# A change to a kernel

A Trainium2 kernel in Tile for eight cores. Each change is traced through the code before it is run; then its result is given, and at the end why.

## The inputs

From the reference program:

~~~python
D_MODEL = 1024
BATCH = 1
SEQ = 512
DEPTH = 1
DEC_BATCH = 1
DEC_SEQ = 1024
PAST_LEN = 128
GRID_W = 64
N_Q_HEADS = 16
N_KV_HEADS = 4
HEAD_DIM = 64
Q_BLOCK = 128
ROPE_THETA = 10000.0
AXIS_DIM = HEAD_DIM // 2
Q_WIDTH = N_Q_HEADS * HEAD_DIM
KV_WIDTH = N_KV_HEADS * HEAD_DIM
SSM_WIDTH = 512
SSM_GROUP = 16
N_SSM_GROUPS = SSM_WIDTH // SSM_GROUP
SSM_STATE = 64
N_DIRECTIONS = 2
STEP_MIN = 1e-3
STEP_MAX = 1e-1
D_FF = 4 * D_MODEL
EPS = 1e-6
IN_WIDTH = Q_WIDTH + 2 * KV_WIDTH + SSM_WIDTH + 2 * D_MODEL
SPLIT_POINTS = (
    Q_WIDTH,
    Q_WIDTH + KV_WIDTH,
    Q_WIDTH + 2 * KV_WIDTH,
    Q_WIDTH + 2 * KV_WIDTH + SSM_WIDTH,
    Q_WIDTH + 2 * KV_WIDTH + SSM_WIDTH + D_MODEL,
)
kernel_name = "hybrid_gated_s5_axial_gqa_encoder"
~~~

The reference program's inputs, by name, type and shape, before any split over the cores:

~~~text
x_prompt: bfloat16 [1, 512, 1024]
x_sample: bfloat16 [1, 1024, 1024]
norm_mix: bfloat16 [1, 1024]
w_in: bfloat16 [1, 1024, 4096]
q_norm: bfloat16 [1, 64]
k_norm: bfloat16 [1, 64]
w_attn_proj: bfloat16 [1, 1024, 1024]
ssm_lambda_re: bfloat16 [1, 2, 32, 64]
ssm_lambda_im: bfloat16 [1, 2, 32, 64]
ssm_log_step: bfloat16 [1, 2, 32]
ssm_b_re: bfloat16 [1, 2, 32, 64, 16]
ssm_b_im: bfloat16 [1, 2, 32, 64, 16]
ssm_c_re: bfloat16 [1, 2, 32, 16, 64]
ssm_c_im: bfloat16 [1, 2, 32, 16, 64]
ssm_d: bfloat16 [1, 512]
w_glu_a: bfloat16 [1, 512, 1024]
w_glu_b: bfloat16 [1, 512, 1024]
w_out: bfloat16 [1, 1024, 1024]
norm_mlp: bfloat16 [1, 1024]
w_ff1: bfloat16 [1, 1024, 4096]
w_ff2: bfloat16 [1, 4096, 1024]
~~~

## The kernel

This version passes the check below. Parts that the changes do not touch are left out, as marked.

~~~python
import numpy as np
import ml_dtypes
import concourse.bass as bass
from concourse import mybir
from concourse.alu_op_type import AluOpType as A
ACT = mybir.ActivationFunctionType
BF = mybir.dt.bfloat16
F32 = mybir.dt.float32
FH = mybir.dt.float16
AX = mybir.AxisListType.X
PI = float(np.pi)
TWO_PI = float(2 * np.pi)
EPS = 1e-6
GROUP = [list(range(8))]
DBG = False
def input_shard_spec():
    c = ("core_a", "core_b", "hbm")
    return {
        "ssm_lambda_re": (None, None, c, None),
        "ssm_lambda_im": (None, None, c, None),
        "ssm_log_step": (None, None, c),
        "ssm_b_re": (None, None, c, None, None),
        "ssm_b_im": (None, None, c, None, None),
        "ssm_c_re": (None, None, c, None, None),
        "ssm_c_im": (None, None, c, None, None),
        "ssm_d": (None, c),
    }
def _tables():
# ... lines 29 to 34 left out
    inv = 10000.0 ** (-np.arange(0, 32, 2, dtype=np.float64) / 32)
    ang = np.concatenate([(tok // 64)[..., None] * inv, (tok % 64)[..., None] * inv], -1)
    rope = np.concatenate([np.cos(ang).reshape(128, -1), np.sin(ang).reshape(128, -1)], 1).astype(np.float16)
    mag = np.zeros((128, 19))
# ... lines 39 to 46 left out
    nu = np.tile(np.arange(128), (128, 1))
    small = np.concatenate([mag, an, nu], 1).astype(np.float32)
    ident = np.eye(128)
    id16 = np.tile(np.eye(16), (8, 1))
    par = np.stack([np.arange(128) % 2 == 0, np.arange(128) % 2 == 1], 1).astype(np.float64)
    bfc = np.concatenate([ident, 2 * ident, np.ones((128, 128)), id16, par, np.tile(np.eye(128)[:, :16], (1, 8))], 1).astype(ml_dtypes.bfloat16)
    return rope, small, bfc
def kernel(tc, ins, outs):
    nc = tc.nc
    V, S, G, T = nc.vector, nc.scalar, nc.gpsimd, nc.tensor
# ... lines 57 to 61 left out
    def dump(name, ap):
        if DBG:
            d = nc.dram_tensor("dbg_" + name, list(ap.shape), ap.dtype)
            nc.sync.dma_start(out=d[:], in_=ap)
    w_in = ins["w_in"][0].rearrange("(k p) f -> p k f", p=128)
    x_s = ins["x_sample"][0].rearrange("(n t) d -> n t d", t=8)
# ... lines 68 to 75 left out
    def PA():
        return pa.tile([128, 2, 512], F32, name="psa")
    def PB():
        return pb.tile([128, 512], F32, name="psb")
    def PBH(dt=BF):
        return pb.tile([128, 1024], dt, name="psb")
# ... lines 82 to 84 left out
    qs = ExitStack()
    qp = qs.enter_context(tc.sbuf_pool(name="qp", bufs=1))
    pq3 = qs.enter_context(tc.sbuf_pool(name="pq3", bufs=3))
    wq = qp.tile([128, 8, 320], BF, name="wq")
    gT = keep.tile([128, 16], BF, name="gT")
    cb = keep.tile([128, 530], BF, name="cb")
    ident, ident2, ones = cb[:, 0:128], cb[:, 128:256], cb[:, 256:384]
    id16, par, rep = cb[:, 384:400], cb[:, 400:402], cb[:, 402:530]
    sm = pool.tile([128, 166], F32, name="sm")
    prm = pool.tile([128, 12], BF, name="prm")
    bri = pool.tile([128, 2, 4, 16], BF, name="bri")
    cn = pool.tile([64, 2, 128], BF, name="cn")
    dcol = pool.tile([16, 4], BF, name="dcol")
    gqk = pool.tile([128, 128], BF, name="gqk")
    rp = pool.tile([128, 2, 12, 32], FH, name="rp")
    xTt = [wts.tile([128, 4096], BF, name="w") for _ in range(3)]
    xTv = [t[:].rearrange("p (t k n) -> p t k n", t=4, k=8) for t in xTt]
    x_pt = ins["x_prompt"][0].rearrange("(p j) d -> p j d", j=4)
    xo_s = keep.tile([128, 1024], BF, name="xo_s")
    xo_p = keep.tile([128, 1024], BF, name="xo_p")
    ncd = es.enter_context(nc.allow_non_contiguous_dma(reason="parameter columns"))
    for j in range(2):
        nc.sync.dma_start_transpose(out=xTv[2][:, j], in_=x_pt[:, j, :])
    pid = nc.sync.partition_id()
    nc.scalar.dma_start(out=wq[:, :, 0:128], in_=w_in[:, :, bass.ds(pid_a * 128, 128)])
    nc.scalar.dma_start(out=wq[:, :, 128:192], in_=w_in[:, :, bass.ds((pid_a // 2) * 64 + 1024, 64)])
    nc.scalar.dma_start(out=wq[:, :, 192:256], in_=w_in[:, :, bass.ds((pid_a // 2) * 64 + 1280, 64)])
    nc.scalar.dma_start(out=wq[:, :, 256:320], in_=w_in[:, :, bass.ds(pid_a * 64 + 1536, 64)])
    nc.sync.dma_start(out=xo_s[:], in_=x_s[:, bass.ds(pid, 1), :])
    nc.sync.dma_start(out=xo_p[:], in_=x_p[:, bass.ds(pid, 1), :].broadcast_to([64, 2, 1024]))
    S.preload_act_table_set("natural_log_exp_and_others")
    nc.sync.dma_start(out=rp[:], in_=rope_d[:].rearrange("p (a t d) -> p a t d", a=2, t=12))
    for j in range(2, 4):
        nc.sync.dma_start_transpose(out=xTv[2][:, j], in_=x_pt[:, j, :])
    nc.gpsimd.dma_start(out=gT[:, 0:8], in_=ins["norm_mix"][0].rearrange("(k p) -> p k", p=128))
    nc.gpsimd.dma_start(out=gqk[:, 0:64], in_=ins["q_norm"][0].partition_broadcast(128))
    nc.gpsimd.dma_start(out=gqk[:, 64:128], in_=ins["k_norm"][0].partition_broadcast(128))
    nc.gpsimd.dma_start(out=cb[:], in_=bfc_d[:])
    for d in range(2):
        r = slice(64 * d, 64 * d + 64)
        nc.gpsimd.dma_start(out=prm[r, 8:12], in_=ins["ssm_log_step"][0, d].partition_broadcast(64))
        nc.gpsimd.dma_start(out=prm[r, 4:8], in_=ins["ssm_lambda_im"][0, d].rearrange("g p -> p g"))
        nc.gpsimd.dma_start(out=prm[r, 0:4], in_=ins["ssm_lambda_re"][0, d].rearrange("g p -> p g"))
    nc.gpsimd.dma_start(out=sm[:], in_=small_d[:])
    gTf = keep.tile([128, 16], F32, name="gTf")
    xn_own = keep.tile([128, 8, 192], FH, name="xn_own")
    yx = keep.tile([128, 4, 192], BF, name="yx")
    OTx = keep.tile([128, 8, 192], BF, name="OTx")
    OT = keep.tile([128, 8, 192], BF, name="OT")
    yT = keep.tile([128, 4, 192], BF, name="yT")
    tA = keep.tile([128, 8, 192], BF, name="tA")
    tS = keep.tile([128, 8, 192], BF, name="tS")
    idenh = keep.tile([128, 128], FH, name="idenh")
    parf = pool.tile([128, 2], F32, name="parf")
    G.tensor_copy(out=idenh[:], in_=ident)
    idenh = idenh[:]
    G.tensor_copy(out=parf[:], in_=par)
    Va = pool.tile([128, 12, 65], BF, name="Va")
    kTa = pool.tile([128, 12, 128], FH, name="kTa")
    G.memset(Va[:, :, 64:65], 1.0)
    qTa = [pool.tile([128, 512], FH, name=f"qTa{i}") for i in range(4)]
    Gd = pool.tile([128, 2, 4, 192], F32, name="Gd")
    Gs = pool.tile([128, 2, 4, 192], F32, name="Gs")
    cph = pool.tile([128, 2, 4, 192], F32, name="cph")
    cb0, cbq = cph[:, :, :, 0:128], Gd[:, :, :, 0:128]
    pf = pool.tile([128, 12], F32, name="pf")
    step, re1, r8 = (pool.tile([128, 4], F32, name=n) for n in ("step", "re1", "r8"))
    tt2 = pool.tile([128, 2, 4], F32, name="tt2")
    tq2 = pool.tile([128, 2, 4], F32, name="tq2")
    th, th8 = tt2[:, 0], tt2[:, 1]
    NP = 19
    mag = pool.tile([128, 4, NP], F32, name="mag")
    ang = pool.tile([128, 2, 4, NP], F32, name="ang")
    anq = pool.tile([128, 2, 4, NP], F32, name="anq")
    P = pool.tile([128, 2, 4, NP], F32, name="P")
    e_m, e_a, nu = sm[:, 0:19], sm[:, 19:38], sm[:, 38:166]
    wqs = qp.tile([128, 8, 320], FH, name="wqs")
    V.tensor_copy(out=gTf[:, 0:8], in_=gT[:, 0:8])
    for k in range(8):
        if k in (0, 2, 3, 5, 6):
            V.tensor_scalar_mul(out=wqs[:, k, :], in0=wq[:, k, :], scalar1=gTf[:, k:k + 1])
        else:
            S.activation(out=wqs[:, k, :], in_=wq[:, k, :], func=ACT.Copy, scale=gTf[:, k:k + 1])
    Zp = [pool.tile([128, 2, 4, 10, 16], BF, name=f"Zp{d}") for d in range(2)]
    G.memset(Zp[0][64:128], 0.0)
    G.memset(Zp[1][0:64], 0.0)
    ssq = pool.tile([128, 2], F32, name="ssq")
    rsx = pool.tile([128, 2], F32, name="rsx")
    def own_sq():
        junk = pw.tile([128, 1024], BF, name="junk")
        S.activation(out=junk[:], in_=xo_s[:], func=ACT.Square, accum_out=ssq[:, 0:1])
        junk2 = pw.tile([128, 1024], BF, name="junk")
        S.activation(out=junk2[:], in_=xo_p[:], func=ACT.Square, accum_out=ssq[:, 1:2])
        G.tensor_scalar(out=ssq[:], in0=ssq[:], scalar1=1.0 / 1024, scalar2=EPS, op0=A.mult, op1=A.add)
        S.activation(out=rsx[:], in_=ssq[:], func=ACT.Ln)
        S.activation(out=rsx[:], in_=rsx[:], func=ACT.Exp, scale=-0.5)
    def own_norm():
        xn_s = pw.tile([128, 1024], FH, name="junk")
        V.tensor_scalar_mul(out=xn_s[:], in0=xo_s[:], scalar1=rsx[:, 0:1])
        xn_p = pw.tile([128, 1024], FH, name="junk")
        V.tensor_scalar_mul(out=xn_p[:], in0=xo_p[:], scalar1=rsx[:, 1:2])
        return xn_s, xn_p
    def own_t(xn_s, xn_p):
        gmix = gTf[:, 0:8]
        pt = PBH(FH)
        for k in range(8):
            T.transpose(out=pt[:, k * 128:(k + 1) * 128], in_=xn_s[:, k * 128:(k + 1) * 128], identity=idenh)
        pt2 = PBH(FH)
        for k in range(8):
            T.transpose(out=pt2[:, k * 128:(k + 1) * 128], in_=xn_p[:, k * 128:(k + 1) * 128], identity=idenh)
        V.tensor_tensor(out=xn_own[:, :, 0:128], in0=pt[:].rearrange("p (k n) -> p k n", k=8),
                        in1=gmix.unsqueeze(2).broadcast_to([128, 8, 128]), op=A.mult)
        V.tensor_tensor(out=xn_own[:, :, 128:192], in0=pt2[:].rearrange("p (k n h) -> p k n h", k=8, h=2)[:, :, :, 0],
                        in1=gmix.unsqueeze(2).broadcast_to([128, 8, 64]), op=A.mult)
    def wtile(src):
        t = wts.tile([128, 4096], BF, name="w")
        return t[:].rearrange("p (k f) -> p k f", k=src.shape[1]), src
    def wload(ts, after=None):
        tv, src = ts
        i = nc.sync.dma_start(out=tv, in_=src)
        if after is not None:
            tc.add_manual_dep(i.ins, after.ins.name, mybir.DependencyInfo(
                mybir.DependencyClass.Sync, mybir.DependencyReason.DATA), reason="load order")
        return tv
    def wload2(src, after=None):
        return wload(wtile(src), after)
    def gates2(i, mm):
        ps = PB()
        dst = tA if i < 2 else tS
        m0 = (i % 2) * 4 + 2 * mm
        def half(m2, act=True):
            for k in range(8):
                T.matmul(ps[:, m2 * 192:(m2 + 1) * 192], lhsT=wg[i][:, k, (2 * mm + m2) * 128:(2 * mm + m2 + 1) * 128], rhs=xn_own[:, k, :],
                         start=(k == 0), stop=(k == 7))
            if m2 == 1 and act:
                fin()
        def fin():
            S.activation(out=dst[:, m0:m0 + 2, :], in_=ps[:, 0:384].rearrange("p (a b) -> p a b", a=2), func=ACT.Tanh, scale=0.5)
        return half, fin
    def gates(i, mm, defer=False):
        half, fin = gates2(i, mm)
        half(0)
        half(1, act=not defer)
        return fin
    Us = pool.tile([128, 4, 8, 16], BF, name="Us")
    Up = pool.tile([128, 4, 2, 4, 16], BF, name="Up")
    qab = pool.tile([128, 12, 128], FH, name="qab")
    qr65 = pool.tile([128, 12, 2, 65], FH, name="qr65")
    kr = pool.tile([128, 12, 2, 64], FH, name="kr")
    a_smp = wts.tile([128, 8, 192], F32, name="w")
    a_pmt = qp.tile([128, 4, 192], F32, name="a_pmt")
    vu = qp.tile([128, 12, 128], FH, name="vu")
    rqk = pool.tile([128, 12, 3], F32, name="rqk")
    bbuf = {}
    def a_all(t):
        return a_smp[:, t:t + 2] if t < 8 else a_pmt[:, t - 8:t - 6]
    def qkvu(pair):
        ps = PA()
        for i in range(2):
            t = 2 * pair + i
            for k in range(8):
                T.matmul(ps[:, i, 0:320], lhsT=xTv[t // 4][:, t % 4, k, :], rhs=wqs[:, k, :], start=(k == 0), stop=(k == 7))
        t0 = 2 * pair
        ts = slice(t0, t0 + 2)
        qk = ps[:, :, 0:192]
        qf = pq3.tile([128, 2, 192], F32, name="qf")
        S.activation(out=qf[:], in_=qk, func=ACT.Copy)
        sq = pq3.tile([128, 2, 192], FH, name="sq")
        S.activation(out=sq[:], in_=qk, func=ACT.Square, scale=0.125)
        S.activation(out=vu[:, ts], in_=ps[:, :, 192:320], func=ACT.Copy)
        b_ = pq3.tile([128, 2, 192], F32, name="b_")
        bbuf[pair] = b_
        G.tensor_tensor(out=b_[:].rearrange("p t (a b) -> p t a b", b=2),
                        in0=qf[:].rearrange("p t (a b) -> p t a b", b=2)[:, :, :, ::-1],
                        in1=CS[1][:, ts, :].rearrange("p t (a b) -> p t a b", b=2), op=A.mult)
        V.tensor_tensor(out=a_all(t0), in0=qf[:], in1=CS[0][:, ts, :], op=A.mult)
        V.tensor_reduce(out=rqk[:, ts], in_=sq[:].rearrange("p t (h d) -> p t h d", h=3), axis=AX, op=A.add)
    def qkadd(pair, e=None):
        a_ = a_all(2 * pair)
        (e or G).tensor_tensor(out=a_, in0=a_, in1=bbuf[pair][:], op=A.add)
    wg = [wtile(w_in[:, :, 2048 + 512 * i:2560 + 512 * i]) for i in range(3)]
    wg[0] = wload(wg[0])
    scrw = wts.tile([128, 4096], BF, name="w")
    bbr = scrw[:, 0:1024].rearrange("p (a g f) -> p a g f", a=2, g=4)
    WB = scrw[:, 1024:2048].rearrange("p (a g t c) -> p a g t c", a=2, g=4, t=8)
    Kx = scrw[:, 2048:3008].rearrange("p (g f) -> p g f", g=4)
    def wb_bar():
        G.tensor_tensor(out=bb[:, 0], in0=fr.unsqueeze(2).broadcast_to([128, 4, 16]), in1=bri[:, 0], op=A.mult)
        u1 = Gs[:, 0, 0:1, 0:64].rearrange("p o (g c) -> p (o g) c", g=4)
        u2 = Gs[:, 0, 1:2, 0:64].rearrange("p o (g c) -> p (o g) c", g=4)
        G.tensor_tensor(out=u1, in0=fi.unsqueeze(2).broadcast_to([128, 4, 16]), in1=bri[:, 1], op=A.mult)
        G.tensor_tensor(out=bb[:, 0], in0=bb[:, 0], in1=u1, op=A.subtract)
        G.tensor_tensor(out=bb[:, 1], in0=fr.unsqueeze(2).broadcast_to([128, 4, 16]), in1=bri[:, 1], op=A.mult)
        G.tensor_tensor(out=u2, in0=fi.unsqueeze(2).broadcast_to([128, 4, 16]), in1=bri[:, 0], op=A.mult)
        G.tensor_tensor(out=bb[:, 1], in0=bb[:, 1], in1=u2, op=A.add)
        for a in range(2):
            G.tensor_copy(out=bbr[:, a].rearrange("p g (t c) -> p g t c", t=8), in_=bb[:, a].unsqueeze(2).broadcast_to([128, 4, 8, 16]))
    def wb_mul():
        sh = [128, 4, 8, 16]
        br, bi = (bb[:, a].unsqueeze(2).broadcast_to(sh) for a in range(2))
        pr, pi = (P[:, a, :, 10:18].unsqueeze(3).broadcast_to(sh) for a in range(2))
        wt_ = [qp.tile([128, 4, 8, 16], F32, name=f"wt{i}") for i in range(2)]
        G.tensor_tensor(out=wt_[0][:], in0=pr, in1=br, op=A.mult)
        G.tensor_tensor(out=wt_[1][:], in0=pi, in1=bi, op=A.mult)
        G.tensor_tensor(out=WB[:, 0], in0=wt_[0][:], in1=wt_[1][:], op=A.subtract)
        G.tensor_tensor(out=wt_[0][:], in0=pr, in1=bi, op=A.mult)
        G.tensor_tensor(out=wt_[1][:], in0=pi, in1=br, op=A.mult)
        G.tensor_tensor(out=WB[:, 1], in0=wt_[0][:], in1=wt_[1][:], op=A.add)
    def b_bar():
        G.tensor_scalar(out=nr, in0=P[:, 0, :, 18], scalar1=-1.0, scalar2=None, op0=A.add)
        G.tensor_copy(out=ni, in_=P[:, 1, :, 18])
        G.tensor_tensor(out=t1, in0=nr, in1=lre, op=A.mult)
        G.tensor_tensor(out=t2, in0=ni, in1=lim, op=A.mult)
        G.tensor_tensor(out=t1, in0=t1, in1=t2, op=A.add)
        G.tensor_tensor(out=fr, in0=t1, in1=den, op=A.mult)
        G.tensor_tensor(out=t1, in0=ni, in1=lre, op=A.mult)
        G.tensor_tensor(out=t2, in0=nr, in1=lim, op=A.mult)
        G.tensor_tensor(out=t1, in0=t1, in1=t2, op=A.subtract)
        G.tensor_tensor(out=fi, in0=t1, in1=den, op=A.mult)
    def qknorm(t0, nt):
        ts = slice(t0, t0 + nt)
        V.scalar_tensor_tensor(out=rqk[:, ts], in0=msx[:, ts].unsqueeze(2).broadcast_to([128, nt, 3]), scalar=EPS, in1=rqk[:, ts], op0=A.mult, op1=A.add)
        S.activation(out=rqk[:, ts], in_=rqk[:, ts], func=ACT.Ln)
        S.activation(out=rqk[:, ts], in_=rqk[:, ts], func=ACT.Exp, scale=-0.5)
    rsall = pool.tile([128, 8, 2], F32, name="rsall")
    msx = pool.tile([128, 12], F32, name="msx")
    rs = pool.tile([128, 12], F32, name="rs")
    rpr = rsall[:, :, 1].rearrange("p (h j) -> p j h", h=2)
    tq = pool.tile([128, 4], F32, name="tq")
    cT = pool.tile([128, 2, 4, 16], FH, name="cT")
    npi = pool.tile([128, 4, 10], F32, name="npi")
    dpp = pool.tile([128, 4], F32, name="dpp")
    zt = [pool.tile([128, 4, 10, 16], F32, name=f"zt{i}") for i in range(2)]
    kT2 = pool.tile([128, 12, 128], FH, name="kT2")
    qT2 = pool.tile([128, 12, 128], FH, name="qT2")
    def vscale(t0, nt):
        ts = slice(t0, t0 + nt)
        G.tensor_tensor(out=Va[:, ts, 0:64], in0=vu[:, ts, 0:64], in1=rs[:, ts].unsqueeze(2).broadcast_to([128, nt, 64]), op=A.mult)
    def uscale(t0, nt):
        ts = slice(t0, t0 + nt)
        u = vu[:, ts, 64:128].rearrange("p t (g c) -> p g t c", g=4)
        rb = rs[:, ts].unsqueeze(1).unsqueeze(3).broadcast_to([128, 4, nt, 16])
        if t0 < 8:
            G.tensor_tensor(out=Us[:], in0=u, in1=rb, op=A.mult)
        else:
            for i in range(2):
                G.tensor_tensor(out=Up[:, :, i], in0=u, in1=rb, op=A.mult)
    def qkfin(t):
        tt = slice(t, t + 2)
        V.tensor_tensor(out=kr[:, tt, 0, :], in0=a_all(t)[:, :, 128:192],
                        in1=rqk[:, tt, 2:3].broadcast_to([128, 2, 64]), op=A.mult)
        V.tensor_tensor(out=qab[:, tt, :].rearrange("p t (h d) -> p t h d", h=2),
                        in0=a_all(t)[:, :, 0:128].rearrange("p t (h d) -> p t h d", h=2),
                        in1=rqk[:, tt, 0:2].unsqueeze(3).broadcast_to([128, 2, 2, 64]), op=A.mult)
        G.tensor_copy(out=kr[:, tt, 1, :], in_=kr[:, tt, 0, :])
        G.tensor_copy(out=qr65[:, tt, :, 0:64], in_=qab[:, tt, :].rearrange("p t (h d) -> p t h d", h=2))
    def qkT(t0, nt):
        p1 = PBH(FH)
        p2 = PBH(FH)
        for i in range(nt):
            T.transpose(out=p1[:, i * 128:(i + 1) * 128], in_=kr[:, t0 + i].rearrange("p a d -> p (a d)"), identity=idenh)
        for i in range(nt):
            T.transpose(out=p2[:, i * 128:(i + 1) * 128], in_=qab[:, t0 + i], identity=idenh)
        S.activation(out=qT2[:, t0:t0 + nt].rearrange("p t n -> p (t n)"), in_=p2[:, 0:nt * 128], func=ACT.Copy)
        V.tensor_copy(out=kT2[:, t0:t0 + nt].rearrange("p t n -> p (t n)"), in_=p1[:, 0:nt * 128])
    def kTcopy(t0, nt):
        G.tensor_copy(out=kTa[0:64, t0:t0 + nt], in_=kT2[0:64, t0:t0 + nt])
    o_sb = qab
    def smax(t, kt0, nkt):
        ps = PA()
        for h in range(2):
            r = slice(64 * h, 64 * h + 64)
            T.matmul(ps[:, h, :], lhsT=qT2[r, t, :], rhs=kT2[r, kt0:kt0 + 4].rearrange("p t n -> p (t n)"), start=True, stop=True)
        V.tensor_reduce(out=qr65[:, t, :, 64], in_=ps[:], axis=AX, op=A.max, negate=True)
    own_sq()
    G.tensor_copy(out=rsall[:, 0:2, :], in_=xTv[2][:, :, 0, 0:1].rearrange("p (a b) o -> p a (b o)", b=2))
    with tc.collective(replica_groups=GROUP, shared_outs=[rsall[:]], sems=2) as cc:
        r0, r1 = cc.sems
        i0 = cc.remote_dma_broadcast_einops(rsall[:], ssq[:], remote_sem=r0, repeat="R p f -> S p R f", local_sem=r1)
        cc.wait_inc(r1, nc.gpsimd.remote_dma_broadcast_local_sem_inc, acquire_for_writing=[ssq[:]])
        cc.wait_inc(r0, i0, acquire=[rsall[:]])
    for t in range(8):
        nc.sync.dma_start_transpose(out=xTv[t // 4][:, t % 4], in_=x_s[:, t, :])
    wg[1] = wload(wg[1])
    for d in range(2):
        r = slice(64 * d, 64 * d + 64)
        nc.sync.dma_start(out=bri[r, 0], in_=ins["ssm_b_re"][0, d].rearrange("g p c -> p g c"))
        nc.sync.dma_start(out=bri[r, 1], in_=ins["ssm_b_im"][0, d].rearrange("g p c -> p g c"))
    for a, nm in enumerate(("ssm_c_re", "ssm_c_im")):
        nc.sync.dma_start(out=cn[:, a, :].rearrange("q (d p) -> q d p", d=2), in_=ins[nm][0].rearrange("d g c p -> (g c) d p"))
    nc.sync.dma_start(out=dcol[:], in_=ins["ssm_d"][0].rearrange("(g c) -> c g", c=16))
    nc.sync.dma_start(out=gT[:, 8:16], in_=ins["norm_mlp"][0].rearrange("(k p) -> p k", p=128))
    wg[2] = wload(wg[2])
    wg.append(wload(wtile(w_in[:, :, 3584:4096])))
    grow = pool.tile([128, 2, 2, 64], F32, name="grow")
    V.tensor_scalar_mul(out=grow[:, 0, 0], in0=gqk[:, 0:64], scalar1=0.125)
    V.tensor_copy(out=grow[:, 0, 1], in_=gqk[:, 64:128])
    gs0 = grow[:, 0].rearrange("p h (a b) -> p (h a) b", b=2)
    gs1 = grow[:, 1].rearrange("p h (a b) -> p (h a) b", b=2)
    V.tensor_scalar_mul(out=gs1[:, :, 0], in0=gs0[:, :, 1], scalar1=-1.0)
    V.tensor_copy(out=gs1[:, :, 1], in_=gs0[:, :, 0])
    CS = [qp.tile([128, 12, 192], FH, name=f"CS{a}") for a in range(2)]
    for a in range(2):
        if a == 1:
            xno = own_norm()
        for h, c in ((0, 0), (1, 2)):
            V.tensor_tensor(out=CS[a][:, :, 64 * c:64 * c + 64].rearrange("p t (d b) -> p t d b", b=2),
                            in0=rp[:, a].unsqueeze(3).broadcast_to([128, 12, 32, 2]),
                            in1=grow[:, a, h].rearrange("p (d b) -> p d b", b=2).unsqueeze(1).broadcast_to([128, 12, 32, 2]), op=A.mult)
        G.tensor_copy(out=CS[a][:, :, 64:128], in_=CS[a][:, :, 0:64])
    qkvu(4)
    own_t(*xno)
    qkadd(4)
    G.memset(kTa[64:128], 0.0)
    G.memset(kTa[64:65], 1.0)
    qTa = [pool.tile([128, 512], FH, name=f"qTa{i}") for i in range(4)]
    for i in range(4):
        G.memset(qTa[i][64:128], 0.0)
    qkvu(5)
    qkadd(5)
    g00, g01 = gates(0, 0, True), gates(0, 1, True)
    V.tensor_copy(out=msx[:, 0:8], in_=rsall[:, :, 0])
    V.tensor_scalar_mul(out=tq[:], in0=rpr[:, :, 0], scalar1=parf[:, 0:1])
    V.scalar_tensor_tensor(out=msx[:, 8:12], in0=rpr[:, :, 1], scalar=parf[:, 1:2], in1=tq[:], op0=A.mult, op1=A.add)
    S.activation(out=rs[:], in_=msx[:], func=ACT.Ln)
    S.activation(out=rs[:], in_=rs[:], func=ACT.Exp, scale=-0.5)
    qknorm(8, 4)
    def seg_zero(eng, t):
        eng.memset(t[:, :, 127:128], 0.0)
        eng.memset(t[:, :, 191:192], 0.0)
    V.tensor_copy(out=pf[:], in_=prm[:])
    lre, lim = pf[:, 0:4], pf[:, 4:8]
    S.activation(out=step[:], in_=pf[:, 8:12], func=ACT.Exp)
    def wrap(t, q):
        M = 12582912.0
        V.tensor_scalar(out=q, in0=t, scalar1=1.0 / TWO_PI, scalar2=M, op0=A.mult, op1=A.add)
        V.tensor_scalar(out=q, in0=q, scalar1=M, scalar2=-TWO_PI, op0=A.subtract, op1=A.mult)
        V.tensor_tensor(out=t, in0=q, in1=t, op=A.add)
    def bg(ap):
        return ap.unsqueeze(1).broadcast_to([128, 4, NP])
    V.tensor_mul(out=re1[:], in0=lre, in1=step[:])
    V.tensor_mul(out=th, in0=lim, in1=step[:])
    V.tensor_scalar(out=th8, in0=th, scalar1=8.0, scalar2=None, op0=A.mult)
    wrap(tt2[:], tq2[:])
    V.tensor_tensor(out=mag[:], in0=bg(e_m), in1=re1[:].unsqueeze(2).broadcast_to([128, 4, NP]), op=A.mult)
    V.tensor_tensor(out=ang[:, 1], in0=bg(e_a), in1=th.unsqueeze(2).broadcast_to([128, 4, NP]), op=A.mult)
    V.tensor_scalar(out=ang[:, 0], in0=ang[:, 1], scalar1=PI / 2, scalar2=None, op0=A.add)
    wrap(ang[:], anq[:])
    S.activation(out=mag[:], in_=mag[:], func=ACT.Exp)
    S.activation(out=r8[:], in_=re1[:], func=ACT.Exp, scale=8.0)
    for g in range(4):
        S.activation(out=cb0[:, 1, g], in_=nu, func=ACT.Copy, scale=tt2[:, 1, g:g + 1])
    sc = pool.tile([128, 8, 4], F32, name="sc")
    nr, ni, den, t1, t2, fr, fi = (sc[:, i] for i in range(7))
    d0 = pool.tile([128, 4, 192], F32, name="d0")
    bb = pool.tile([128, 2, 4, 16], F32, name="bb")
    G.tensor_tensor(out=t1, in0=lre, in1=lre, op=A.mult)
    G.tensor_tensor(out=t2, in0=lim, in1=lim, op=A.mult)
    G.tensor_tensor(out=den, in0=t1, in1=t2, op=A.add)
    qkvu(0)
    qkadd(0)
    for t in (8, 10):
        qkfin(t)
    qkvu(1)
    qkadd(1)
    qkT(8, 4)
    kTcopy(8, 4)
    vscale(8, 4)
    qknorm(0, 4)
    qkvu(2)
    qkadd(2, V)
    for t in (0, 2):
        qkfin(t)
    smax(8, 8, 4)
    smax(9, 8, 4)
    V.tensor_scalar(out=cb0[:, 0], in0=cb0[:, 1], scalar1=PI / 2, scalar2=None, op0=A.add)
    qkvu(3)
    qkadd(3, V)
    qknorm(4, 4)
    for t in (4, 6):
        qkfin(t)
    smax(10, 8, 4)
    smax(11, 8, 4)
    V.reciprocal(out=den, in_=den)
    S.preload_act_table_set("silu_and_others")
    S.activation(out=P[:], in_=ang[:], func=ACT.Sin, scale=1 - 2e-5)
    g00()
    g01()
    S.activation(out=d0[:], in_=r8[:].unsqueeze(2).broadcast_to([128, 4, 192]), func=ACT.Copy)
    for a in range(2):
        wrap(cb0[:, a], cbq[:, a])
    def zbuild():
        pc = PBH()
        for a in range(2):
            T.transpose(out=pc[:, a * 64:(a + 1) * 64], in_=cn[:, a, :], identity=ident[0:64, 0:64])
        pd = PB()
        T.matmul(pd[:, 0:4], lhsT=rep[0:16, :], rhs=dcol[:], start=True, stop=True)
        S.activation(out=cT[:].rearrange("p a g c -> p (a g c)"), in_=pc[:, 0:128], func=ACT.Copy)
        S.activation(out=dpp[:], in_=pd[:, 0:4], func=ACT.Copy)
    zz = pool.tile([128, 4, 16], BF, name="zz")
    def zmul():
        G.tensor_tensor(out=zz[:], in0=id16.unsqueeze(1).broadcast_to([128, 4, 16]), in1=dpp[:].unsqueeze(2).broadcast_to([128, 4, 16]), op=A.mult)
        G.tensor_copy(out=gTf[:, 8:16], in_=gT[:, 8:16])
        sh = [128, 4, 10, 16]
        pr, pi = (P[:, a, :, 0:10].unsqueeze(3).broadcast_to(sh) for a in range(2))
        cr, ci = (cT[:, a].unsqueeze(2).broadcast_to(sh) for a in range(2))
        G.tensor_scalar(out=npi[:], in0=P[:, 1, :, 0:10], scalar1=-1.0, scalar2=None, op0=A.mult)
        for a, (p0, c0, p1, c1) in ((1, (npi[:].unsqueeze(3).broadcast_to(sh), cr, pr, ci)), (0, (pr, cr, pi, ci))):
            G.tensor_tensor(out=zt[0][:], in0=p0, in1=c0, op=A.mult)
            G.tensor_tensor(out=zt[1][:], in0=p1, in1=c1, op=A.mult)
            for d in range(2):
                r = slice(64 * d, 64 * d + 64)
                G.tensor_tensor(out=Zp[d][r, a], in0=zt[0][r], in1=zt[1][r], op=A.subtract)
    mx2 = pool.tile([128, 8, 2, 2], F32, name="mx2")
    def smaxh(t, c):
        pp = PA()
        for h in range(2):
            r = slice(64 * h, 64 * h + 64)
            T.matmul(pp[:, h, :], lhsT=qT2[r, t, :], rhs=kT2[r, 4 * c:4 * c + 4].rearrange("p t n -> p (t n)"), start=True, stop=True)
        V.tensor_reduce(out=mx2[:, t, c, :], in_=pp[:], axis=AX, op=A.max, negate=True)
    def smaxf(t0):
        V.tensor_tensor(out=qr65[:, t0:t0 + 4, :, 64], in0=mx2[:, t0:t0 + 4, 0, :], in1=mx2[:, t0:t0 + 4, 1, :], op=A.min)
    class Att:
        def __init__(self, t0, kt0, nkt):
            self.t0, self.kt0, self.nkt = t0, kt0, nkt
        def qta(self, h):
            p1 = PBH(FH)
            for i in range(4):
                T.transpose(out=p1[0:65, i * 128:(i + 1) * 128], in_=qr65[:, self.t0 + i, h, :], identity=idenh)
            q = qTa[2 * (self.t0 == 0) + h]
            S.activation(out=q[0:65], in_=p1[0:65, 0:512], func=ACT.Copy)
            return q
        def tr(self):
            self.q = [self.qta(h) for h in range(2)]
            self.PT = [None, None]
        def st(self, h, k0, k1):
            if k0 == 0:
                self.PT[h] = p3.tile([128, 8, 512], BF, name="PT")
            for kt in range(k0, k1):
                ps = PB()
                T.matmul(ps[:], lhsT=kTa[:, self.kt0 + kt, :], rhs=self.q[h][:], start=True, stop=True)
                S.activation(out=self.PT[h][:, kt, :], in_=ps[:], func=ACT.Exp)
        def pv(self, h):
            t0 = self.t0
            po = PB()
            for i in range(4):
                for kt in range(self.nkt):
                    T.matmul(po[:, i * 65:(i + 1) * 65], lhsT=self.PT[h][:, kt, i * 128:(i + 1) * 128], rhs=Va[:, self.kt0 + kt, :],
                             start=(kt == 0), stop=(kt == self.nkt - 1))
            po4 = po[:, 0:260].rearrange("p (i d) -> p i d", i=4)
            rc = pw.tile([128, 4], F32, name="rc")
            V.reciprocal(out=rc[:], in_=po4[:, :, 64])
            V.tensor_tensor(out=o_sb[:, t0:t0 + 4, 64 * h:64 * h + 64], in0=po4[:, :, 0:64],
                            in1=rc[:].unsqueeze(2).broadcast_to([128, 4, 64]), op=A.mult)
        def fin(self):
            t0 = self.t0
            p1 = PBH(FH)
            for i in range(4):
                T.transpose(out=p1[:, i * 128:(i + 1) * 128], in_=o_sb[:, t0 + i, :], identity=idenh)
            if t0 < 8:
                S.activation(out=OT[:, t0:t0 + 4, 0:128], in_=p1[:, 0:512].rearrange("p (s n) -> p s n", s=4), func=ACT.Copy)
            else:
                for h in range(2):
                    S.activation(out=OT[:, 4 * h:4 * h + 4, 128:192],
                                 in_=p1[:, 0:512].rearrange("p (j n h) -> p j n h", j=4, h=2)[:, :, :, h], func=ACT.Copy)
    UT = pool.tile([128, 4, 192], BF, name="UT")
    Hs = pool.tile([128, 2, 4, 192], BF, name="Hs")
    WBT = pool.tile([128, 4, 2, 128], BF, name="WBT")
    M = pool.tile([128, 4, 128], BF, name="M")
    def ssm_wbt():
        pc = PBH()
        for g in range(4):
            for a in range(2):
                T.transpose(out=pc[:, (2 * g + a) * 128:(2 * g + a + 1) * 128],
                            in_=WB[:, a, g].rearrange("p t c -> p (t c)"), identity=ident)
        S.activation(out=WBT[:].rearrange("p g a m -> p (g a m)"), in_=pc[:], func=ACT.Copy)
    def ssm_m():
        pp = PA()
        for g in range(4):
            o = pp[:, g // 2, 240 * (g % 2):240 * (g % 2) + 240]
            for a in range(2):
                T.matmul(o[:, 0:112], lhsT=bbr[:, a, g], rhs=Zp[1][:, a, g, 2:9].rearrange("p t c -> p (t c)"), start=(a == 0), stop=(a == 1))
            T.matmul(o[:, 112:128], lhsT=ident, rhs=zz[:, g], start=True, stop=False)
            for a in range(2):
                T.matmul(o[:, 112:128], lhsT=bbr[:, a, g], rhs=Zp[0][:, a, g, 0], start=False, stop=False)
                T.matmul(o[:, 112:128], lhsT=bbr[:, a, g], rhs=Zp[1][:, a, g, 9], start=False, stop=(a == 1))
            for a in range(2):
                T.matmul(o[:, 128:240], lhsT=bbr[:, a, g], rhs=Zp[0][:, a, g, 1:8].rearrange("p t c -> p (t c)"), start=(a == 0), stop=(a == 1))
        S.activation(out=Kx.rearrange("p (h g) f -> p h (g f)", h=2), in_=pp[:, :, 0:480], func=ACT.Copy)
        for t in range(8):
            nc.sync.dma_start(out=M[16 * t:16 * t + 16], in_=Kx[16 * t:16 * t + 16, :, 16 * (7 - t):16 * (7 - t) + 128])
    def ssm_u():
        p1 = PBH()
        for g in range(4):
            T.transpose(out=p1[:, g * 128:(g + 1) * 128], in_=Us[:, g].rearrange("p s c -> p (s c)"), identity=ident)
        for g in range(4):
            T.transpose(out=p1[:, 512 + g * 128:512 + (g + 1) * 128], in_=Up[:, g].rearrange("p a j c -> p (a j c)"), identity=ident)
        S.activation(out=UT[:, :, 0:128], in_=p1[:, 0:512].rearrange("p (g n) -> p g n", g=4), func=ACT.Copy)
        up = p1[:, 512:1024].rearrange("p (g n h) -> p g n h", g=4, h=2)
        S.activation(out=UT[0:64, :, 128:192], in_=up[0:64, :, :, 0], func=ACT.Copy)
        S.activation(out=UT[64:128, :, 128:192], in_=up[64:128, :, :, 1], func=ACT.Copy)
    def ssm_s(gg):
# ... lines 587 to 595 left out
        for i in range(2):
            g = 2 * gg + i
            sv = pss[i][:, 0:384].rearrange("p (a n) -> p a n", a=2)
            m = [Gs[:, 0, 2 * i:2 * i + 2], Gs[:, 1, 2 * i:2 * i + 2]]
            V.tensor_tensor(out=m[0], in0=sv, in1=cph[:, 0, g].unsqueeze(1).broadcast_to([128, 2, 192]), op=A.mult)
            V.tensor_tensor(out=m[1], in0=sv, in1=cph[:, 1, g].unsqueeze(1).broadcast_to([128, 2, 192]), op=A.mult)
            e = V if gg == 0 else G
            e.tensor_tensor(out=Gd[:, 0, g], in0=m[0][:, 0], in1=m[1][:, 1], op=A.add)
            e.tensor_tensor(out=Gd[:, 1, g], in0=m[0][:, 1], in1=m[1][:, 0], op=A.subtract)
    def ssm_scan():
        seg_zero(V, d0)
        for a in range(2):
            seg_zero(V, Gd[:, a])
            V.memset(Gs[:, a, 0, 0:1], 0.0)
        dz = d0[:].rearrange("p g n -> p (g n)")
        for a in range(2):
            gi = Gd[:, a].rearrange("p g n -> p (g n)")
            go = Gs[:, a].rearrange("p g n -> p (g n)")
            V.tensor_tensor_scan(out=go[:, 1:768], data0=dz[:, 0:767], data1=gi[:, 0:767], initial=0.0, op0=A.mult, op1=A.add)
    def ssm_h():
        x4 = pool.tile([128, 4, 192], F32, name="x4")
        v = [(slice(2 * gg, 2 * gg + 2)) for gg in range(2)]
        for gs in v:
            G.tensor_tensor(out=x4[:, gs], in0=Gs[:, 0, gs], in1=cph[:, 1, gs], op=A.mult)
            G.tensor_tensor(out=Gd[:, 0, gs], in0=Gs[:, 0, gs], in1=cph[:, 0, gs], op=A.mult)
        for gg, gs in enumerate(v):
            V.tensor_tensor(out=d0[:, gs], in0=Gs[:, 1, gs], in1=cph[:, 1, gs], op=A.mult)
            (V if gg == 0 else G).tensor_tensor(out=Gd[:, 1, gs], in0=Gs[:, 1, gs], in1=cph[:, 0, gs], op=A.mult)
            V.tensor_tensor(out=Hs[:, 0, gs], in0=Gd[:, 0, gs], in1=d0[:, gs], op=A.subtract)
            V.tensor_tensor(out=Hs[:, 1, gs], in0=Gd[:, 1, gs], in1=x4[:, gs], op=A.add)
    def ssm_y(gg):
        if True:
            ps = PB()
            for i in range(2):
# ... lines 630 to 632 left out
                for a in range(2):
                    for d, n in ((0, slice(0, 128)), (1, slice(127, None, -1))):
                        T.matmul(o, lhsT=Zp[d][:, a, g, 1:9].rearrange("p t c -> p (t c)"), rhs=Hs[:, a, g, n], start=False,
                                 stop=(a == 1 and d == 1))
                o = ps[:, i * 192 + 128:i * 192 + 192]
                T.matmul(o, lhsT=M[:, g], rhs=UT[:, g, 128:192], start=True, stop=False)
                for a in range(2):
                    for d, n in ((0, slice(128, 192)), (1, slice(191, 127, -1))):
                        T.matmul(o, lhsT=Zp[d][:, a, g, 1:9].rearrange("p t c -> p (t c)"), rhs=Hs[:, a, g, n], start=False,
                                 stop=(a == 1 and d == 1))
            S.activation(out=yT[:, 2 * gg:2 * gg + 2, :], in_=ps[:, 0:384].rearrange("p (g n) -> p g n", g=2), func=ACT.Gelu_apprx_tanh)
    zbuild()
    gates(1, 0)
    qkT(0, 8)
    for a in range(2):
        S.activation(out=cb0[:, a], in_=cb0[:, a], func=ACT.Sin, scale=1 - 2e-5)
    for a in range(2):
        G.tensor_tensor(out=P[:, a], in0=P[:, a], in1=mag[:], op=A.mult)
    vscale(0, 8)
    b_bar()
    wb_bar()
    kTcopy(0, 8)
    uscale(8, 4)
    uscale(0, 8)
    for a in range(2):
        G.tensor_copy(out=cph[:, a, :, 128:192], in_=cph[:, a, :, 0:64])
# ... lines 659 to 668 left out
    for nm in ("w_glu_a", "w_glu_b"):
        t = wts.tile([128, 4096], BF, name="w")
        tv = t[:].rearrange("p (g f) -> p g f", g=4)
        src = ins[nm][0].rearrange("(r g c) f -> r c g f", r=8, g=4)
        for r in range(8):
            nc.sync.dma_start(out=tv[16 * r:16 * r + 16], in_=src[r])
        wglu.append(tv)
    smaxh(0, 1)
    g11, _ = gates2(1, 1)
    g11(0)
    smaxh(1, 0)
# ... lines 680 to 722 left out
    aB.st(0, 4, 6)
    g20, _ = gates2(2, 0)
    g20(0)
    aB.st(0, 6, 8)
# ... lines 727 to 737 left out
    with tc.collective(replica_groups=GROUP, shared_outs=[yx[:], OTx[:]], sems=2) as cc:
# ... lines 739 to 741 left out
        aB.pv(1)
        gates(2, 1)
        aB.fin()
        i1 = cc.remote_dma_broadcast_einops(OTx[:], OT[:], remote_sem=ro, rearrange="R p S n -> S p R n")
        gates(3, 0)
        gates(3, 1)
        cc.wait_inc(ry, i0, acquire=[yx[:]])
        cc.wait_inc(ro, i1, acquire=[OTx[:]])
# ... lines 750 to 756 left out
    tM = dp.tile([128, 8, 192], F32, name="tM")
    mT = dp.tile([128, 8, 192], BF, name="mT")
    x2 = dp.tile([128, 8, 192], F32, name="x2")
    hT = dp.tile([128, 8, 192], BF, name="hT")
    x2q = dp.tile([128, 8, 192], BF, name="x2q")
    rT = dp.tile([128, 32, 192], BF, name="rT")
    rr = dp.tile([128, 192], F32, name="rr")
    rrt = dp.tile([128, 1], F32, name="rrt")
    x2t = dp.tile([128, 256], F32, name="x2t")
    idf = dp.tile([128, 128], F32, name="idf")
    G.tensor_copy(out=idf[:], in_=ident)
    def v2(ps):
        return ps[:, 0:384].rearrange("p (a b) -> p a b", a=2)
    def mmgroup(ps, m2, wt, m, rhs, nk, last=True):
        for k in range(nk):
            T.matmul(ps[:, m2 * 192:(m2 + 1) * 192], lhsT=wt[:, k, m * 128:(m + 1) * 128], rhs=rhs[:, k, :],
                     start=(k == 0), stop=(last and k == nk - 1))
    tS1 = dp.tile([128, 8, 192], F32, name="tS1")
    G.tensor_scalar(out=tS1[:], in0=tS[:], scalar1=0.5, scalar2=0.5, op0=A.mult, op1=A.add)
    for mm in range(4):
        psa, psb = PB(), PB()
# ... lines 778 to 781 left out
        tb = dw.tile([128, 2, 192], F32, name="tb")
        S.activation(out=tb[:], in_=v2(psb), func=ACT.Tanh, scale=0.5)
        t3 = dw.tile([128, 2, 192], F32, name="t3")
        g3 = V.scalar_tensor_tensor(out=t3[:], in0=tb[:], scalar=1.0, in1=v2(psa), op0=A.add, op1=A.mult)
        glu0 = g3 if mm == 0 else glu0
        V.tensor_tensor(out=tM[:, 2 * mm:2 * mm + 2], in0=tS1[:, 2 * mm:2 * mm + 2], in1=t3[:], op=A.mult)
    for mm in range(4):
# ... lines 789 to 791 left out
        t4 = dw.tile([128, 2, 192], F32, name="t4")
        V.scalar_tensor_tensor(out=t4[:], in0=tA[:, 2 * mm:2 * mm + 2], scalar=1.0, in1=v2(ps), op0=A.add, op1=A.mult)
        V.tensor_tensor(out=mT[:, 2 * mm:2 * mm + 2], in0=t4[:], in1=tM[:, 2 * mm:2 * mm + 2], op=A.add)
# ... lines 795 to 807 left out
        V.scalar_tensor_tensor(out=hT[:, ms], in0=v2(ps), scalar=0.5, in1=gml[:, ms].unsqueeze(2).broadcast_to([128, 2, 192]),
                               op0=A.mult, op1=A.mult)
        G.tensor_tensor(out=x2q[:, ms], in0=x2[:, ms], in1=x2[:, ms], op=A.mult)
    dump("x2", x2[:])
    for c in range(8):
        for mm in range(2):
# ... lines 814 to 816 left out
            r1 = dw.tile([128, 2, 192], BF, name="r1")
# ... lines 818 to 823 left out
    V.tensor_scalar(out=rr[:], in0=pq[:, 0:192], scalar1=1.0 / 1024, scalar2=EPS, op0=A.mult, op1=A.add)
    V.reciprocal(out=rr[:], in_=rr[:])
# ... lines 826 to 831 left out
    V.tensor_scalar(out=rrt[:], in0=pz[:, 256:257], scalar1=1.0 / 1024, scalar2=EPS, op0=A.mult, op1=A.add)
    V.reciprocal(out=rrt[:], in_=rrt[:])
    out_s = outs[1][0].rearrange("(n t) d -> n t d", t=8)
    out_p = outs[0][0].rearrange("(n t) d -> n t d", t=8)
    def ff2_mm(ps, i, m):
        for k in range(32):
            T.matmul(ps[:, i * 192:(i + 1) * 192], lhsT=w2[m // 2][k // 16][:, k % 16, (m % 2) * 128:(m % 2 + 1) * 128], rhs=rT[:, k, :],
                     start=(k == 0), stop=(k == 31))
    def ff2_out(ps, m, nm):
        t5 = dw.tile([128, nm, 192], F32, name="t5")
        pv = ps[:, 0:192 * nm].rearrange("p (a b) -> p a b", a=nm)
        V.tensor_tensor(out=t5[:], in0=pv, in1=rr[:].unsqueeze(1).broadcast_to([128, nm, 192]), op=A.mult)
        fo = dw.tile([128, nm, 192], BF, name="fo")
        V.tensor_tensor(out=fo[:], in0=t5[:], in1=x2[:, m:m + nm], op=A.add)
        return fo
    def store_s(fs, m):
        nc.sync.dma_start(out=out_s[:, :, 128 * m:128 * m + 256], in_=fs[:])
    def store_p(fp, m):
        nc.sync.dma_start(out=out_p[:, :, 128 * m:128 * m + 256], in_=fp[:])
    def ff2_send(fo, m):
        pt = PBH()
        for m2 in range(2):
            T.transpose(out=pt[:, m2 * 128:(m2 + 1) * 128], in_=fo[:, m2, 0:128], identity=ident)
            T.transpose(out=pt[0:64, 256 + m2 * 128:256 + (m2 + 1) * 128], in_=fo[:, m2, 128:192], identity=ident)
        ys = dw.tile([128, 256], BF, name="ys")
        yp = dw.tile([64, 256], BF, name="yp")
        S.activation(out=ys[:], in_=pt[:, 0:256], func=ACT.Copy)
        V.tensor_copy(out=yp[:], in_=pt[0:64, 256:512])
        send_p(yp, m)
        send_s(ys, m)
    fsa = [dp.tile([128, 8, 256], BF, name=f"fs{i}") for i in range(4)]
    fpa = [dp.tile([64, 8, 256], BF, name=f"fp{i}") for i in range(4)]
    with tc.collective(replica_groups=GROUP, shared_outs=[t[:] for t in fsa + fpa], sems=8) as cc:
        osem = cc.sems
        def send_s(ys, m):
            t = fsa[m // 2]
            i0 = cc.remote_dma_broadcast_einops(t[:], ys[:], remote_sem=osem[m // 2], repeat="R p f -> S p R f")
            cc.wait_inc(osem[m // 2], i0, acquire=[t[:]])
            store_s(t, m)
        def send_p(yp, m):
            t = fpa[m // 2]
            i0 = cc.remote_dma_broadcast_einops(t[:], yp[:], remote_sem=osem[4 + m // 2], repeat="R p f -> S p R f")
            cc.wait_inc(osem[4 + m // 2], i0, acquire=[t[:]])
            store_p(t, m)
# ... lines 876 to 890 left out
        t6 = dw.tile([128, 2, 64], F32, name="t6")
        V.tensor_tensor(out=t6[:], in0=ps[:, 0:128].rearrange("p (a b) -> p a b", a=2), in1=rr[:, 128:192].unsqueeze(1).broadcast_to([128, 2, 64]), op=A.mult)
        fo = dw.tile([128, 2, 64], BF, name="fo6")
        V.tensor_tensor(out=fo[:], in0=t6[:], in1=x2[:, 6:8, 128:192], op=A.add)
# ... lines 895 to 899 left out
        yp = dw.tile([64, 256], BF, name="yp")
# ... lines 901 to 904 left out
        ys = dw.tile([128, 256], BF, name="ys")
        V.scalar_tensor_tensor(out=ys[:], in0=ps2[:, 0:256], scalar=rrt[:, 0:1], in1=x2t[:], op0=A.mult, op1=A.add)
# ... lines 907 to 909 left out
~~~

## The check

Each version is built for the chip and then run in the instruction-level simulator with its race detector on. The run must end, and the outputs must be finite and agree with the reference within bounds. A version can fail by a data race, a semaphore race, a deadlock, NaN or inf, wrong values, a read of memory that it has not written, or a refusal by the build. The simulator fills memory that was never written with NaN and refuses most reads of bytes that still belong to an earlier tile. Tile gives a tile its slot at its first write; tiles of one tag take their slots in the order in which the code first writes them, while other ready work may be reordered; a deadlock over slots is found when the kernel is built.

## Change 1, to the kernel above

~~~diff
--- before.py
+++ after.py
@@ -103,20 +103,23 @@
     xo_s = keep.tile([128, 1024], BF, name="xo_s")
     xo_p = keep.tile([128, 1024], BF, name="xo_p")
     ncd = es.enter_context(nc.allow_non_contiguous_dma(reason="parameter columns"))
-    for j in range(2):
-        nc.sync.dma_start_transpose(out=xTv[2][:, j], in_=x_pt[:, j, :])
+    nc.sync.dma_start_transpose(out=xTv[2][:, 0], in_=x_pt[:, 0, :])
     pid = nc.sync.partition_id()
     nc.scalar.dma_start(out=wq[:, :, 0:128], in_=w_in[:, :, bass.ds(pid_a * 128, 128)])
     nc.scalar.dma_start(out=wq[:, :, 128:192], in_=w_in[:, :, bass.ds((pid_a // 2) * 64 + 1024, 64)])
     nc.scalar.dma_start(out=wq[:, :, 192:256], in_=w_in[:, :, bass.ds((pid_a // 2) * 64 + 1280, 64)])
     nc.scalar.dma_start(out=wq[:, :, 256:320], in_=w_in[:, :, bass.ds(pid_a * 64 + 1536, 64)])
     nc.sync.dma_start(out=xo_s[:], in_=x_s[:, bass.ds(pid, 1), :])
+    nc.sync.dma_start_transpose(out=xTv[2][:, 1], in_=x_pt[:, 1, :])
     nc.sync.dma_start(out=xo_p[:], in_=x_p[:, bass.ds(pid, 1), :].broadcast_to([64, 2, 1024]))
     S.preload_act_table_set("natural_log_exp_and_others")
     nc.sync.dma_start(out=rp[:], in_=rope_d[:].rearrange("p (a t d) -> p a t d", a=2, t=12))
     for j in range(2, 4):
         nc.sync.dma_start_transpose(out=xTv[2][:, j], in_=x_pt[:, j, :])
     nc.gpsimd.dma_start(out=gT[:, 0:8], in_=ins["norm_mix"][0].rearrange("(k p) -> p k", p=128))
+    Zp = [pool.tile([128, 2, 4, 10, 16], BF, name=f"Zp{d}") for d in range(2)]
+    G.memset(Zp[0][64:128], 0.0)
+    G.memset(Zp[1][0:64], 0.0)
     nc.gpsimd.dma_start(out=gqk[:, 0:64], in_=ins["q_norm"][0].partition_broadcast(128))
     nc.gpsimd.dma_start(out=gqk[:, 64:128], in_=ins["k_norm"][0].partition_broadcast(128))
     nc.gpsimd.dma_start(out=cb[:], in_=bfc_d[:])
@@ -165,9 +168,6 @@
             V.tensor_scalar_mul(out=wqs[:, k, :], in0=wq[:, k, :], scalar1=gTf[:, k:k + 1])
         else:
             S.activation(out=wqs[:, k, :], in_=wq[:, k, :], func=ACT.Copy, scale=gTf[:, k:k + 1])
-    Zp = [pool.tile([128, 2, 4, 10, 16], BF, name=f"Zp{d}") for d in range(2)]
-    G.memset(Zp[0][64:128], 0.0)
-    G.memset(Zp[1][0:64], 0.0)
     ssq = pool.tile([128, 2], F32, name="ssq")
     rsx = pool.tile([128, 2], F32, name="rsx")
     def own_sq():
@@ -357,6 +357,21 @@
             T.matmul(ps[:, h, :], lhsT=qT2[r, t, :], rhs=kT2[r, kt0:kt0 + 4].rearrange("p t n -> p (t n)"), start=True, stop=True)
         V.tensor_reduce(out=qr65[:, t, :, 64], in_=ps[:], axis=AX, op=A.max, negate=True)
     own_sq()
+    grow = pool.tile([128, 2, 2, 64], F32, name="grow")
+    V.tensor_scalar_mul(out=grow[:, 0, 0], in0=gqk[:, 0:64], scalar1=0.125)
+    V.tensor_copy(out=grow[:, 0, 1], in_=gqk[:, 64:128])
+    gs0 = grow[:, 0].rearrange("p h (a b) -> p (h a) b", b=2)
+    gs1 = grow[:, 1].rearrange("p h (a b) -> p (h a) b", b=2)
+    V.tensor_scalar_mul(out=gs1[:, :, 0], in0=gs0[:, :, 1], scalar1=-1.0)
+    V.tensor_copy(out=gs1[:, :, 1], in_=gs0[:, :, 0])
+    CS = [qp.tile([128, 12, 192], FH, name=f"CS{a}") for a in range(2)]
+    def rope_table(a):
+        for h, c in ((0, 0), (1, 2)):
+            V.tensor_tensor(out=CS[a][:, :, 64 * c:64 * c + 64].rearrange("p t (d b) -> p t d b", b=2),
+                            in0=rp[:, a].unsqueeze(3).broadcast_to([128, 12, 32, 2]),
+                            in1=grow[:, a, h].rearrange("p (d b) -> p d b", b=2).unsqueeze(1).broadcast_to([128, 12, 32, 2]), op=A.mult)
+        G.tensor_copy(out=CS[a][:, :, 64:128], in_=CS[a][:, :, 0:64])
+    rope_table(0)
     G.tensor_copy(out=rsall[:, 0:2, :], in_=xTv[2][:, :, 0, 0:1].rearrange("p (a b) o -> p a (b o)", b=2))
     with tc.collective(replica_groups=GROUP, shared_outs=[rsall[:]], sems=2) as cc:
         r0, r1 = cc.sems
@@ -376,30 +391,11 @@
     nc.sync.dma_start(out=gT[:, 8:16], in_=ins["norm_mlp"][0].rearrange("(k p) -> p k", p=128))
     wg[2] = wload(wg[2])
     wg.append(wload(wtile(w_in[:, :, 3584:4096])))
-    grow = pool.tile([128, 2, 2, 64], F32, name="grow")
-    V.tensor_scalar_mul(out=grow[:, 0, 0], in0=gqk[:, 0:64], scalar1=0.125)
-    V.tensor_copy(out=grow[:, 0, 1], in_=gqk[:, 64:128])
-    gs0 = grow[:, 0].rearrange("p h (a b) -> p (h a) b", b=2)
-    gs1 = grow[:, 1].rearrange("p h (a b) -> p (h a) b", b=2)
-    V.tensor_scalar_mul(out=gs1[:, :, 0], in0=gs0[:, :, 1], scalar1=-1.0)
-    V.tensor_copy(out=gs1[:, :, 1], in_=gs0[:, :, 0])
-    CS = [qp.tile([128, 12, 192], FH, name=f"CS{a}") for a in range(2)]
-    for a in range(2):
-        if a == 1:
-            xno = own_norm()
-        for h, c in ((0, 0), (1, 2)):
-            V.tensor_tensor(out=CS[a][:, :, 64 * c:64 * c + 64].rearrange("p t (d b) -> p t d b", b=2),
-                            in0=rp[:, a].unsqueeze(3).broadcast_to([128, 12, 32, 2]),
-                            in1=grow[:, a, h].rearrange("p (d b) -> p d b", b=2).unsqueeze(1).broadcast_to([128, 12, 32, 2]), op=A.mult)
-        G.tensor_copy(out=CS[a][:, :, 64:128], in_=CS[a][:, :, 0:64])
+    xno = own_norm()
     qkvu(4)
     own_t(*xno)
+    rope_table(1)
     qkadd(4)
-    G.memset(kTa[64:128], 0.0)
-    G.memset(kTa[64:65], 1.0)
-    qTa = [pool.tile([128, 512], FH, name=f"qTa{i}") for i in range(4)]
-    for i in range(4):
-        G.memset(qTa[i][64:128], 0.0)
     qkvu(5)
     qkadd(5)
     g00, g01 = gates(0, 0, True), gates(0, 1, True)
@@ -441,38 +437,42 @@
     G.tensor_tensor(out=t1, in0=lre, in1=lre, op=A.mult)
     G.tensor_tensor(out=t2, in0=lim, in1=lim, op=A.mult)
     G.tensor_tensor(out=den, in0=t1, in1=t2, op=A.add)
+    for t in (8, 10):
+        qkfin(t)
     qkvu(0)
     qkadd(0)
-    for t in (8, 10):
-        qkfin(t)
+    qkT(8, 4)
     qkvu(1)
     qkadd(1)
-    qkT(8, 4)
+    qknorm(0, 4)
+    V.tensor_scalar(out=cb0[:, 0], in0=cb0[:, 1], scalar1=PI / 2, scalar2=None, op0=A.add)
+    wrap(cb0[:, 0], cbq[:, 0])
     kTcopy(8, 4)
     vscale(8, 4)
-    qknorm(0, 4)
     qkvu(2)
-    qkadd(2, V)
+    qkadd(2)
     for t in (0, 2):
         qkfin(t)
+    wrap(cb0[:, 1], cbq[:, 1])
+    qknorm(4, 2)
+    qkvu(3)
+    qkadd(3, V)
+    qknorm(6, 2)
+    for t in (4, 6):
+        qkfin(t)
+    G.memset(kTa[64:128], 0.0)
+    G.memset(kTa[64:65], 1.0)
+    qTa = [pool.tile([128, 512], FH, name=f"qTa{i}") for i in range(4)]
+    for i in range(4):
+        G.memset(qTa[i][64:128], 0.0)
     smax(8, 8, 4)
     smax(9, 8, 4)
-    V.tensor_scalar(out=cb0[:, 0], in0=cb0[:, 1], scalar1=PI / 2, scalar2=None, op0=A.add)
-    qkvu(3)
-    qkadd(3, V)
-    qknorm(4, 4)
-    for t in (4, 6):
-        qkfin(t)
-    smax(10, 8, 4)
-    smax(11, 8, 4)
     V.reciprocal(out=den, in_=den)
     S.preload_act_table_set("silu_and_others")
     S.activation(out=P[:], in_=ang[:], func=ACT.Sin, scale=1 - 2e-5)
     g00()
     g01()
     S.activation(out=d0[:], in_=r8[:].unsqueeze(2).broadcast_to([128, 4, 192]), func=ACT.Copy)
-    for a in range(2):
-        wrap(cb0[:, a], cbq[:, a])
     def zbuild():
         pc = PBH()
         for a in range(2):
@@ -642,8 +642,12 @@
                                  stop=(a == 1 and d == 1))
             S.activation(out=yT[:, 2 * gg:2 * gg + 2, :], in_=ps[:, 0:384].rearrange("p (g n) -> p g n", g=2), func=ACT.Gelu_apprx_tanh)
     zbuild()
-    gates(1, 0)
+    g10, _ = gates2(1, 0)
+    g10(0)
     qkT(0, 8)
+    smax(10, 8, 4)
+    smax(11, 8, 4)
+    g10(1)
     for a in range(2):
         S.activation(out=cb0[:, a], in_=cb0[:, a], func=ACT.Sin, scale=1 - 2e-5)
     for a in range(2):
~~~

### Trace

1. The diff, in order.
 - Hunk 1: the transpose load into `xTv[2][:, 1]` moves behind the load of `xo_s`. `Zp` and its two `G.memset` calls move up among the gpsimd loads, and their old place goes.
 - Hunk 2: `grow`, `gs0`, `gs1`, `CS` and a new `rope_table(a)` move before the first collective. `rope_table(0)` is called there.
 - Hunk 3: the old table loop goes. `xno = own_norm()` now precedes `qkvu(4)`, and `rope_table(1)` comes after `own_t(*xno)`. The memsets of `kTa` rows 64 to 127 and of `qTa` leave this place.
 - Hunk 4: `qkfin(8)`, `qkfin(10)`, `qkT(8, 4)` and `qknorm(0, 4)` move. `qkadd(2)` goes from Vector to GpSimd. `qknorm(4, 4)` is split into two halves. The wraps of `cb0` move up. The `kTa` and `qTa` memsets come back after `qkfin(6)`.
 - Hunk 5: `gates(1, 0)` becomes `g10(0)` and `g10(1)`, with `qkT(0, 8)`, `smax(10)` and `smax(11)` between them (tags `psb`, `psa`).

2. Does the moved transpose load leave a block unwritten? `j` = 0, 1, 2, 3 are still each loaded once into `xTv[2][:, j]`, all before `G.tensor_copy(out=rsall[:, 0:2, :], in_=xTv[2][:, :, 0, 0:1]...)`. The transposes stay on the sync queue. The Trainium skill (DMA: Bandwidth & Descriptors) warns of transposes from two streams in flight together; only SP issues them in the printed lines, and it says a transpose beside ordinary DMAs needs nothing. This place closes.

3. Do the early `Zp` memsets still come before their partner writes? `Zp[0][64:128]` and `Zp[1][0:64]` are zeroed, while `zmul` later writes `Zp[d][r, a]` with `r` = 0:64 for `d` = 0 and 64:128 for `d` = 1. The halves are disjoint and every reader is in functions called later. `Zp` needs only `pool`, already used for `sm`. This place closes.

4. `rope_table(0)`: are its operands written? `gqk[:, 0:64]` and `gqk[:, 64:128]` come from the gpsimd loads, `rp` from the sync load, and `grow` is filled in both `0` and `1` of its first axis. Columns written in `CS[0]` are 0:64 and 128:192 by Vector and 64:128 by GpSimd, so all 192. All operands are SBUF. `CS[0]` is complete, for all 12 tiles.

5. `CS[1]`: who writes it, and when does the first reader come? Its only writer is `rope_table(1)`. The new order reads:
 `xno = own_norm()`, `qkvu(4)`, `own_t(*xno)`, `rope_table(1)`, `qkadd(4)`.
 In `qkvu(pair)` with `pair` = 4, `t0` = 8 and `ts` = 8:10. It contains
 `G.tensor_tensor(out=b_..., in0=qf..., in1=CS[1][:, ts, :]..., op=A.mult)`.
 So the call reads `CS[1][:, 8:10, 0:192]` before any line has written a byte of that tile.

6. Could the scheduler put the later write first? Tile derives its dependencies from the order in which instructions are traced. Here the read is traced first and the Vector and GpSimd writes of `CS[1]` after it, so the only edge is write-after-read: `rope_table(1)` has to wait for the multiply. Nothing makes the read wait for the write.

7. Could an earlier write have filled it under another name? `CS = [qp.tile([128, 12, 192], FH, name=f"CS{a}") for a in range(2)]` is now executed once, before `rope_table(0)`, and `rope_table(0)` touches `CS[0]` only. In the old loop both `a` = 0 and `a` = 1 ran before `qkvu(4)`; the diff removed that. Since a tile gets its slot at its first write, `CS[1]` does not even have a slot when it is read. Pair 4 is the only damaged one in value terms: `qkvu(5)` and pairs 0 to 3 follow `rope_table(1)`.

8. What would follow if the read were let through? `b_` for tiles 8 and 9 would hold never-written bytes (NaN in the simulator); `qkadd(4)` would add them into `a_pmt`, and `qkfin(8)` would carry them into `kr` and `qab`. The access itself comes earlier than any output.

9. The remaining order in hunk 4. `qknorm(8, 4)` precedes `qkfin(8)`, which precedes `qkT(8, 4)`. `qknorm(0, 4)` follows `qkvu(1)`, so `rqk[:, 0:4]` is filled. `qknorm(4, 2)` follows `qkvu(2)` (tiles 4, 5) and `qknorm(6, 2)` follows `qkvu(3)` (6, 7). `qkadd(2)` on GpSimd has SBUF operands only, `a_smp` and `b_`. These close.

10. The `cb0` wraps: is `cb0[:, 1]` wrapped before `cb0[:, 0]` is derived from it? `V.tensor_scalar(out=cb0[:, 0], in0=cb0[:, 1], ...)` comes first, then `wrap(cb0[:, 0], ...)`, then `wrap(cb0[:, 1], ...)`. Each wrap uses its own half of `cbq`, in `Gd`, whose first printed data write is in `ssm_s`. It closes.

11. The `kTa` memsets now follow `kTcopy(8, 4)`. That copy writes rows 0:64, the memsets rows 64:128; row 64 is set to 1.0 after the zeroing. The reader is `Att.st`, and `smax` reads `kT2` instead. `qTa` is read only through `qta`. The calls to `Att` are in left-out lines, after `zbuild()`. It closes.

12. Hunk 5 slots: `g10` holds one `psb` tile while `qkT(0, 8)` takes two. The buffer count is in a left-out line; earlier `g00` and `g01` hold two while `qkT(8, 4)` takes two more. A `qkT` tile is released by its own copy, which does not depend on `g10(1)`, so one spare slot beside `g10` must be recycled at worst once `p2` or `p1` is evacuated. `p1` and `p2` are both written before either copy in program order, but those copies run on other engines, so no cycle arises from them. `smax(10)` and `smax(11)` use `psa`, and their `qr65` columns are written before the `Att` reads. No fault is seen.

13. Weighing: one fault, certain on every schedule, is the read of `CS[1][:, 8:10]` in `qkvu(4)` ahead of its only writer. It is met before anything that later hunks touch. NaN downstream is the secondary description; the first event is a read of a tile that nobody has written. The forecast is a failure as an unwritten read.

Verdict before the run: it reads memory that it has not written, or goes out of bounds (chance of passing: 3 in 100).

### Result

The version read memory that it had not written, or went out of bounds.

~~~text
concourse.bass_interp.WorkerFailure: Worker process crashed during simulation: 3 (exit code 1), 4 (exit code 1), 5 (exit code 1), 7 (exit code 1), 8 (exit code 1)
Worker 3 raised RuntimeError: Attempt to read data for sbuf tensor CS1_248 (id: 79) accessed memory that's uninitialized
(The other workers' errors are in this exception's `raised`, and on stderr.)
~~~

## Trying a fix

Step 5 of the trace found this fault: the message's sbuf tensor CS1_248 is `CS[1]`, which `qkvu(4)` reads at `CS[1][:, ts, :]` before `rope_table(1)`, its only writer. A repair must trace that call ahead of `qkvu(4)`; after `own_norm()` it keeps the version's early `rope_table(0)` and its other moves.

~~~diff
--- before.py
+++ after.py
@@ -393,7 +393,7 @@
     wg.append(wload(wtile(w_in[:, :, 3584:4096])))
     xno = own_norm()
+    rope_table(1)
     qkvu(4)
     own_t(*xno)
-    rope_table(1)
     qkadd(4)
     qkvu(5)
~~~

Both halves of `CS` are now written in full before the first multiply that reads them, so that multiply waits for the Vector and GpSimd writes. The move adds no tile and no PSUM use. The risk left is a fault that the early stop hid, or one over slots in the new order: the `psb` order around `g10(0)` and `qkT(0, 8)`, or slots of the `junk` tag. Both looked closed in the trace, so a pass is likely. Chance of passing: 88 in 100.

The patched version passed the check.

The pass confirms that tracing `rope_table(1)` ahead of `qkvu(4)` closes the fault, in the check and not on a chip. It is a cure. It gives up the table's place behind `qkvu(4)` and `own_t(*xno)`. "A repair must trace that call ahead of `qkvu(4)`" is too strong: only the multiply that reads `CS[1]` has to follow. "Both looked closed in the trace" is wrong for `junk`: no step of the trace speaks of that tag. Its tiles are in the printed `own_sq` and `own_norm`, and what is left out is the buffer count of their pool. The call could also stand directly after `rope_table(0)`, which was not tried. No hunk was tested alone.

## Why change 1 failed

The rule comes from the check, which refused this read of memory that nobody has written, together with the code's order: Tile orders the conflicting accesses that it sees as traced, so outside a run-time loop a write traced later does not feed an earlier read of the same tile. In the passing kernel the loop `for a in range(2)` filled both tables before `qkvu(4)`. A chip, not run, would multiply by whatever bytes the slot held; keys and queries of tiles 8 and 9 would be wrong unless those bytes happened to be the table.

The trace in hindsight. The forecast was right, by the real cause. Steps 5 and 6, and step 7 on the earlier writers, decided it.

Step 7 goes too far in "`CS[1]` does not even have a slot when it is read": the version built, and the message reports uninitialized bytes of a named tensor, so the read had an address. Step 12 holds: the copies of `p1` and `p2` are their last readers and do not wait for `g10(1)`. The count of `psb` slots is in a left-out line, but the failing version was built, where a deadlock over slots is found, and the patched version keeps that order of `g10`, `qkT(0, 8)` and `smax` and passed. Step 8 is loose: the multiply writes `b_`, so it would hold products made with never-written bytes, not such bytes themselves. Step 11 is loose on `qTa`: `qta` writes rows 0 to 64 of it, and the read is in `Att.st`. The remaining closings in steps 2 to 4 and 9 to 11 fit the same pass.

To carry over. When a write of a tile is moved later, or a read of it earlier, find the first call whose body reads those bytes, including inside helper functions, and check that a write of all of them is traced before the read.
